# A change to a kernel

A Trainium2 kernel in Tile. Each change is traced through the code before it is run; then its result is given, and at the end why.

## The inputs

From the reference program:

~~~python
D_MODEL = 1024
BATCH = 1
SEQ = 512
DEPTH = 2
DEC_BATCH = 1
DEC_SEQ = 256
PAST_LEN = 128
GRID_W = 64
HEAD_DIM = 64
NA_HEADS = 8
NA_WIDTH = NA_HEADS * HEAD_DIM
NA_WIN_H_MAX = 8
NA_WIN_W = 16
GQA_Q_HEADS = 8
GQA_KV_HEADS = 2
GQA_Q_WIDTH = GQA_Q_HEADS * HEAD_DIM
GQA_KV_WIDTH = GQA_KV_HEADS * HEAD_DIM
ROPE_AXIS_DIM = HEAD_DIM // 2
ROPE_THETA = 10000.0
Q_BLOCK = 128
EPS = 1e-6
IN_SPLITS = (NA_WIDTH, NA_WIDTH, NA_WIDTH, NA_WIDTH,
             GQA_Q_WIDTH, GQA_KV_WIDTH, GQA_KV_WIDTH, GQA_Q_WIDTH,
             D_MODEL, D_MODEL)
D_IN = sum(IN_SPLITS)
kernel_name = "hybrid_natten_gqa_axial_encoder"
_drawn_inputs = setup_inputs
def setup_inputs(seed: int = 0) -> dict:
    key = jax.random.key(seed)
    ks = jax.random.split(key, 16)
    f32 = jnp.float32
    d = D_MODEL
    nrm = lambda k, shape: jax.random.normal(k, shape, dtype=f32)
    return {
        "x_prompt": nrm(ks[0], (BATCH, SEQ, d)),
        "x_sample": nrm(ks[1], (DEC_BATCH, DEC_SEQ, d)),
        "c_prompt": nrm(ks[2], (BATCH, d)),
        "c_sample": nrm(ks[3], (DEC_BATCH, d)),
        "norm_g": 1.0 + 0.02 * nrm(ks[4], (DEPTH, d)),
        "w_ada": nrm(ks[5], (DEPTH, d, 3 * d)) * (0.5 * d ** -0.5),
        "b_ada": 0.01 * nrm(ks[6], (DEPTH, 3 * d)),
        "w_in": nrm(ks[7], (DEPTH, d, D_IN)) * d ** -0.5,
        "b_gate": 0.01 * nrm(ks[8], (DEPTH, 2 * d)),
        "rpb": 0.02 * nrm(ks[9], (DEPTH, NA_HEADS, 2 * NA_WIN_H_MAX - 1, 2 * NA_WIN_W - 1)),
        "q_norm_g": 1.0 + 0.02 * nrm(ks[10], (DEPTH, HEAD_DIM)),
        "k_norm_g": 1.0 + 0.02 * nrm(ks[11], (DEPTH, HEAD_DIM)),
        "w_pa": nrm(ks[12], (DEPTH, NA_WIDTH, d)) * NA_WIDTH ** -0.5,
        "w_pb": nrm(ks[13], (DEPTH, GQA_Q_WIDTH, d)) * GQA_Q_WIDTH ** -0.5,
        "w_out": nrm(ks[14], (DEPTH, d, d)) * d ** -0.5,
        "final_g": 1.0 + 0.02 * nrm(ks[15], (d,)),
    }
def setup_inputs(seed=0):
    import zlib
    import numpy as np
    out = dict(_drawn_inputs(seed))
    spreads = {}
    factors = {'norm_g': 8.0,
     'b_ada': 8.0,
     'b_gate': 8.0,
     'rpb': 8.0,
     'q_norm_g': 8.0,
     'k_norm_g': 8.0,
     'final_g': 2.847}
    for name, (base, spread) in spreads.items():
        noise = np.random.default_rng([zlib.crc32(name.encode()), seed]).standard_normal(out[name].shape)
        drawn = base * np.exp(spread * noise) if base else spread * noise
        out[name] = __import__('jax').numpy.asarray(drawn.astype(out[name].dtype))
    for name, factor in factors.items():
        out[name] = (out[name] * factor).astype(out[name].dtype)
    return out
~~~

## The kernel

This version passes the check below. Parts that the changes do not touch are left out, as marked.

~~~python
from contextlib import ExitStack
import concourse.bass as bass
import concourse.tile as tile
from concourse import mybir
from concourse._compat import with_exitstack
F32 = mybir.dt.float32
F32R = mybir.dt.float32r
BF16 = mybir.dt.bfloat16
I32 = mybir.dt.int32
AF = mybir.ActivationFunctionType
ALU = mybir.AluOpType
AX = mybir.AxisListType
D = 1024
KC = 8
NP = 512
NS = 256
NT = NP + NS
DEPTH = 2
EPS = 1e-6
# ... lines 20 to 22 left out
def trunk(ctx: ExitStack, tc: tile.TileContext, xT, wst, wad, vec, gain, trig, mask, eye, rpb, yT):
    nc = tc.nc
    A, V, G, T, S = nc.scalar, nc.vector, nc.gpsimd, nc.tensor, nc.sync
    const = ctx.enter_context(tc.tile_pool(name="const", bufs=1))
    hidp = ctx.enter_context(tc.tile_pool(name="hidp", bufs=1))
    wp = ctx.enter_context(tc.tile_pool(name="wp", bufs=2))
    vp = ctx.enter_context(tc.tile_pool(name="vp", bufs=2))
    genp = ctx.enter_context(tc.tile_pool(name="genp", bufs=1))
    ppool = ctx.enter_context(tc.tile_pool(name="ppool", bufs=4))
    ptp = ctx.enter_context(tc.tile_pool(name="ptp", bufs=2))
    up = ctx.enter_context(tc.tile_pool(name="up", bufs=1))
    bmp = ctx.enter_context(tc.tile_pool(name="bmp", bufs=2))
    smp = ctx.enter_context(tc.tile_pool(name="smp", bufs=6))
    drp = ctx.enter_context(tc.tile_pool(name="drp", bufs=1, space=bass.MemoryType.DRAM))
    ps_acc = ctx.enter_context(tc.tile_pool(name="ps_acc", bufs=3, space=bass.MemoryType.PSUM))
    ps_s = ctx.enter_context(tc.tile_pool(name="ps_s", bufs=2, space=bass.MemoryType.PSUM))
    ps_t = ctx.enter_context(tc.tile_pool(name="ps_t", bufs=2, space=bass.MemoryType.PSUM))
    ps_o = ctx.enter_context(tc.tile_pool(name="ps_o", bufs=1, space=bass.MemoryType.PSUM))
    ident = const.tile([128, 128], F32, name="ident")
    ones = const.tile([128, 128], F32, name="ones")
    masks = const.tile([128, 4, 256], BF16, name="masks")
# ... lines 44 to 47 left out
    ada_t = {}
# ... lines 49 to 59 left out
    v_fg = vecs[:, 112:120]
    def pitch(ap):
        return ap.ap[0]
    def mm(out, lhsT, rhs, start, stop):
        T.matmul(out=out, lhsT=lhsT, rhs=rhs, start=start, stop=stop, skip_group_check=True)
    free = [f"g{i}" for i in range(NGEN)]
    owner = {}
    def galloc(shape, dtype, name):
        tag = free.pop(0)
        t = genp.tile(shape, dtype, tag=tag, name=name)
        owner[id(t)] = (tag, t)
        return t
    def gfree(t):
        tag, _ = owner.pop(id(t))
        free.append(tag)
    step_no = [0]
    later = {}
# ... lines 77 to 82 stand in the diff
    def defer(k, fn):
        later.setdefault(step_no[0] + k, []).append(fn)
    def run_later():
        for fn in later.pop(step_no[0], []):
            fn()
    def slot_one():
        for fn in slots.pop(0):
            fn()
    def step(fn):
# ... lines 92 to 97 stand in the diff
                credit[0] -= 1.0
                slot_one()
        else:
            credit[0] = 0.0
        if side:
            scredit[0] += srate[0]
# ... lines 104 to 108 left out
    def side_one():
        for fn in side.pop(0):
            fn()
    def flush_later():
        while later:
            step_no[0] += 1
            run_later()
    raws = {}
    wts = {}
    n_half = wst.shape[0]
    loaded = [0]
    def w_load(upto):
        while loaded[0] < min(upto, n_half):
            i = loaded[0]
            r = wp.tile([128, 1024], F32, tag="raw", name="raw")
            S.dma_start(out=r, in_=wst[i])
            raws[i] = r
            loaded[0] += 1
# ... lines 127 to 146 left out
        hi, lo = wts[name]
        r = raws.pop(i)
        rv = r.rearrange("p (k n) -> p k n", k=4)
        h = hi[:, 4 * k:4 * k + 4, :]
        A.activation(out=h, in_=rv, func=AF.Copy)
        V.tensor_sub(out=lo[:, 4 * k:4 * k + 4, :], in0=rv, in1=h.bitcast(F32))
        done_split[0] += 1
        w_load(i + 3)
    def need_split(name):
        a, n = chunk_of[name]
        while done_split[0] < a + n:
            split_one()
    def ahead(name, at):
        a, n = chunk_of[name]
        nxt = a + n
        if done_split[0] <= nxt + 1 and done_split[0] >= nxt and nxt < len(splits):
            nm = splits[nxt][0]
            nn = chunk_of[nm][1]
# ... lines 165 to 205 stand in the diff
        a = smp.tile([128, n], F32, tag=f"na{n}", name="na", bufs=1)
        V.tensor_scalar(out=y.bitcast(I32), in0=x.bitcast(I32), scalar1=1, scalar2=None,
                        op0=ALU.logical_shift_right)
        V.tensor_scalar(out=y.bitcast(I32), in0=y.bitcast(I32), scalar1=-1, scalar2=0x5F3759DF,
                        op0=ALU.mult, op1=ALU.add)
        for _ in range(3):
            V.scalar_tensor_tensor(out=a, in0=y, scalar=-0.5, in1=y, op0=ALU.mult, op1=ALU.mult)
# ... lines 213 to 245 stand in the diff
        key = ("shift", "a", "gate")[sec]
        dst = ada_t[l, key]
        cols, n = ada_cols.pop((l, sec))
        if n == 4:
            V.tensor_add(out=ada_sc, in0=cols[:, :, 0:2], in1=cols[:, :, 2:4])
            src = ada_sc
        else:
            src = cols[:, :, 0:2]
# ... lines 254 to 257 left out
        V.tensor_add(out=ada_sc, in0=src, in1=b)
# ... lines 259 to 265 left out
        A.activation(out=rows[0:n, :], in_=acc[0:n, :], func=AF.Copy)
# ... lines 267 to 274 left out
        V.tensor_copy(out=cols[:, 2 * i:2 * i + 2, 0:n], in_=pt[:, :, 0:n])
        if i == 3:
            ada_fin(l, sec)
    def ada_slots(l, sec, split, alloc, free_, ahead_):
        out = [[] for _ in range(16 + ahead_ + 4)]
        raw = {}
        hl = {}
        cell = {}
# ... lines 283 to 315 left out
        for k in range(16):
# ... lines 317 to 320 left out
            if k % 4 == 3:
                out[k + ahead_ + 1].append(lambda k=k: rows_(k // 4))
                out[k + ahead_ + 2].append(lambda k=k: col_(k // 4))
        return out
    def pool_alloc(kind, shape, dtype):
        if kind == "raw":
            return ppool.tile(shape, dtype, tag="p", name="adaraw")
# ... lines 328 to 356 stand in the diff
                        cur[b] = ps_acc.tile([128, 2, 256], F32, tag="acc", name="acct")
                    i = 2 * b + j // 2
                    for k in range(4 * (j % 2), 4 * (j % 2) + 4):
# ... lines 360 to 382 stand in the diff
                    def f(g=g, m=m, k0=k0, kk=kk):
# ... lines 384 to 406 stand in the diff
        base = v4[:, tiles]
        off = base.offset
# ... lines 409 to 411 left out
        src = acc.rearrange("p t (r e d) -> p (t r) e d", e=2, d=64)
        A.activation(out=hi_o, in_=src, func=AF.Copy)
        V.tensor_sub(out=lo_o, in0=src, in1=hi_o.bitcast(F32))
    def evac_q(Q, hp, src, sl, fold=False, scale=0.125):
# ... lines 416 to 434 left out
        A.activation(out=h, in_=src[p0:p0 + 64], func=AF.Copy)
        A.activation(out=Kh[p1:p1 + 64, sl], in_=src[p0:p0 + 64], func=AF.Copy)
        V.tensor_sub(out=Kl[p0:p0 + 64, sl], in0=src[p0:p0 + 64], in1=h.bitcast(F32))
        V.tensor_sub(out=Kl[p1:p1 + 64, sl], in0=src[p0:p0 + 64], in1=h.bitcast(F32))
    def evac_o(dst, hp, op, o, n):
        p0 = 64 * hp
        p1 = 64 - p0
        tmp = smp.tile([128, NP], F32, tag="otmp", name="otmp", bufs=1)
        A.activation(out=tmp[p0:p0 + 64, 0:n], in_=op[p1:p1 + 64, 0:n], func=AF.Copy, scale=0.5)
        V.scalar_tensor_tensor(out=dst[p0:p0 + 64, o:o + n], in0=op[p0:p0 + 64, 0:n], scalar=0.5,
                               in1=tmp[p0:p0 + 64, 0:n], op0=ALU.mult, op1=ALU.add)
    def evac_pt(t):
        h = ptp.tile([128, 2, 256], F32R, tag="pth", name="pth")
        lo = ptp.tile([128, 2, 256], F32R, tag="ptl", name="ptl")
        A.activation(out=h, in_=t, func=AF.Copy)
        V.tensor_sub(out=lo, in0=t, in1=h.bitcast(F32))
# ... lines 451 to 454 left out
        S.dma_start(out=U[:, 0:473], in_=bass.AP(base.tensor, base.offset + 236, [[15, 16], [1, 8], [1, 473]]))
        S.dma_start(out=U[:, 474:474 + 709], in_=bass.AP(base.tensor, base.offset, [[15, 32], [1, 4], [1, 709]]))
        bm = bmp.tile([128, 4, 256], F32, tag="bm", name="bm")
        pp = pitch(U)
        def pv(kc0, nk):
            return bass.AP(U.tensor, U.offset + 472 - 15 * kc0, [pp, [-15, nk], [-1, 8]])
# ... lines 461 to 469 left out
        G.tensor_copy(out=bm[:, 2, 160:256], in_=masks[:, 2, 160:256])
        add(bm[:, 3, 96:256], masks[:, 3, 96:256], sv(0, 40), 4)
        G.tensor_copy(out=bm[:, 3, 0:96], in_=masks[:, 3, 0:96])
        return bm
    def na_slots(l, h, base, Q, Kh, Kl, v4, dst, on_done, first):
        st = {}
        hp = h % 2
        hi4 = h % 4
        def at(k, fn):
            while len(slots_abs) <= base + k:
                slots_abs.append([])
            slots_abs[base + k].append(fn)
# ... lines 482 to 496 left out
        def bias_max(u):
            sp = st.pop(("s", u))
            P = ppool.tile([128, 2, 256], F32, tag="p", name="p")
            ss = smp.tile([128, 8], F32, tag="ss", name="ss")
            bm = st["bm"]
# ... lines 502 to 505 left out
            st["p", u] = (P, ss)
        def exps(u):
            P, ss = st["p", u]
            for j in range(2):
                A.activation(out=P[:, j, :], in_=P[:, j, :], func=AF.Exp, scale=-1.0,
                             bias=ss[:, j:j + 1], accum_out=ss[:, 2 + j:3 + j])
# ... lines 512 to 520 stand in the diff
            t = ps_t.tile([128, 2, 256], F32, tag="t", name="tp")
            if w == 2:
                for b in range(2):
                    for j in range(2):
                        T.transpose(t[:, b, 128 * j:128 * j + 128], p_of(4 + j, b), ident)
            else:
                for q in range(2):
                    blk = 2 * w + q
                    if blk in (0, 3):
                        src = p_of(0, 0 if blk == 0 else 1)
                        o = t[:, q, :]
                        T.transpose(bass.AP(o.tensor, o.offset, [pitch(o), [192, 2], [1, 64]]), src, ident)
                        T.transpose(t[:, q, 64:192], p_of(1 if blk == 0 else 3, 0 if blk == 0 else 1), ident)
                    else:
                        T.transpose(t[:, q, 0:128], p_of(blk, 1), ident)
                        T.transpose(t[:, q, 128:256], p_of(blk + 1, 0), ident)
            st["t", w] = t
        def ev(w):
            st["pt", w] = evac_pt(st.pop(("t", w)))
# ... lines 540 to 564 left out
        for u in range(3):
            at(u, lambda u=u: scores(u))
            at(u + 1, lambda u=u: bias_max(u))
            at(u + 2, lambda u=u: exps(u))
            at(u + 3, lambda u=u: norm(u))
        at(3, on_done)
        at(6, lambda: trans(0))
# ... lines 572 to 583 stand in the diff
        vi = 2 * (h // 4) + hp
        def at(k, fn):
            while len(slots_abs) <= base + k:
                slots_abs.append([])
            slots_abs[base + k].append(fn)
# ... lines 589 to 602 left out
            ss = smp.tile([128, 8], F32, tag="ss", name="gss")
# ... lines 604 to 609 left out
        def exps(i):
            sp, ss = st["s", i]
            P = ppool.tile([128, 512], F32, tag="p", name="gp")
            if i < 4:
                A.activation(out=P, in_=sp, func=AF.Exp, bias=ss[:, 0:1], accum_out=ss[:, 2:3])
            else:
                for j in range(2):
                    A.activation(out=P[:, 256 * j:256 * j + 256], in_=sp[:, 256 * j:256 * j + 256], func=AF.Exp,
                                 bias=ss[:, j:j + 1], accum_out=ss[:, 2 + j:3 + j])
            st["p", i] = P
        def norm(i):
            _, ss = st.pop(("s", i))
            P = st["p", i]
# ... lines 623 to 631 stand in the diff
                for j in range(2):
                    if half < 2:
                        b = 2 * w + q
                        src = st["p", 2 * half + j][:, 128 * b:128 * b + 128]
                    else:
                        src = st["p", 4][:, 256 * j + 128 * q:256 * j + 128 * q + 128]
                    T.transpose(t[:, q, 128 * j:128 * j + 128], src, ident)
            st["t", half, w] = t
        def ev(half, w):
            st["pt", half, w] = evac_pt(st.pop(("t", half, w)))
        def pv(half):
            o = ps_o.tile([128, NP], F32, tag="o", name="go")
            nb = 4 if half < 2 else 2
            n = 0
            for b in range(nb):
                for pt in st["pt", half, b // 2]:
                    mm(o[:, 0:256], vg[:, (b if half < 2 else 4 + b), vi, :], pt[:, b % 2, :], n == 0, n == 2 * nb - 1)
                    n += 1
# ... lines 650 to 677 stand in the diff
        n = len(slots_abs) if upto is None else min(upto, len(slots_abs))
        while pushed[0] < n:
            slots.append(slots_abs[pushed[0]])
            pushed[0] += 1
    pushed = [0]
    order = []
    for l in range(DEPTH):
        order += [("va", l, 0), ("va", l, 1)]
        order += [("pair", l, p) for p in range(4)]
        order += [("qb", l, 0), ("qb", l, 1), ("kvb", l)]
        order += [("za", l, 0), ("za", l, 1)]
        for i in range(4):
            order += [("ga", l, i), ("pa", l, i)]
# ... lines 691 to 697 stand in the diff
    todo = list(order)
    def nxt(name):
        assert todo.pop(0) == name, name
    with tc.manual_schedule():
        A.dma_start(out=vecs, in_=vec)
        A.dma_start(out=ident, in_=eye)
        V.memset(ones, 1.0)
# ... lines 705 to 711 stand in the diff
        V.tensor_scalar(out=cs, in0=u, scalar1=0.5, scalar2=None, op0=ALU.mult)
        c4 = cst[:, 0:32].rearrange("p (k f) -> p k f", f=4)
        csv = cs.rearrange("p (k g) -> p k g", g=2)
# ... lines 715 to 722 stand in the diff
            start[i + 16] += sl
        k = 0
# ... lines 725 to 757 stand in the diff
            slot_base = 0
            for p in range(4):
                nxt(("pair", l, p))
                Qs = [galloc([128, NT], F32R, "Q") for _ in range(2)]
                Khs = [galloc([128, NT], F32R, "Kh") for _ in range(2)]
                Kls = [galloc([128, NT], F32R, "Kl") for _ in range(2)]
# ... lines 764 to 788 left out
            for w in range(2):
                tb = galloc([128, 6, 2, 64], F32, "tab")
                for s in range(2):
                    V.tensor_mul(out=tb[:, :, s, :], in0=tr[:, :, s, :],
                                 in1=gn[:, 2 * w + s].unsqueeze(1).to_broadcast([128, 6, 64]))
                tabs.append(tb)
            gfree(gn)
            gfree(tr)
            GQ = [None] * 8
# ... lines 798 to 827 stand in the diff
                V.tensor_scalar(out=ss, in0=ss, scalar1=1.0 / 64, scalar2=EPS, op0=ALU.mult, op1=ALU.add)
# ... lines 829 to 840 stand in the diff
                cell = {}
                token_chunk(("qb", l, i), lambda b, acc: rope_evac(4, tabs[0], cell, b, acc))
                def fin():
                    cell["o"] = rope_finish(4, cell)
# ... lines 845 to 950 left out
            merged = {}
            rate[0] = len(slots) / 60.0
            for br, (gk, pk) in enumerate((("ga", "pa"), ("gb", "pb"))):
                if br == 1:
                    while slots:
                        slot_one()
                    rate[0] = 1.0
# ... lines 958 to 964 stand in the diff
                    nxt((gk, l, i))
                    ths = {}
                    def gev(m, g, ps, i=i, ths=ths):
                        c, n = RNG[g]
# ... lines 969 to 971 left out
                        A.activation(out=ths[m][:, c:c + n], in_=ps, func=AF.Tanh, scale=0.5,
                                     bias=bgh[:, bc:bc + 1])
                    feat_chunk((gk, l, i), hid, KC, gev)
                    nxt((pk, l, i))
                    def yev(m, g, ps, i=i, ths=ths):
# ... lines 977 to 981 left out
                        if g == 1:
                            if br == 0:
                                mrg[k] = t
                            else:
                                def fin():
# ... lines 987 to 997 stand in the diff
                                    gfree(t)
                                    merged[k] = (hi, lo)
                                defer(1 + m, fin)
                    feat_chunk((pk, l, i), oaz, 4, yev)
                flush_later()
                for hi, lo in oaz.values():
                    gfree(hi)
                    gfree(lo)
            xn_tiles = [vp.tile([128, 4, NT], F32, tag="v", name="xn") for _ in range(2)]
            xn = [xn_tiles[k // 4][:, k % 4, :] for k in range(KC)]
# ... lines 1008 to 1054 stand in the diff
    f = np.float32
    g = {k: np.asarray(v) for k, v in inputs.items()}
    def to_T(x, rows):
        cols = x.shape[0] // rows
        return x.reshape(rows, cols, D).transpose(1, 0, 2).reshape(rows * cols, D).T
    xT = np.concatenate([to_T(g["x_prompt"][0], 8), to_T(g["x_sample"][0], 4)], axis=1)
    w_in, w_ada = g["w_in"], g["w_ada"]
    offs = np.cumsum([0, 512, 512, 512, 512, 512, 128, 128, 512, 1024, 1024])
    qa, ka, va, za, qb, kb, vb, zb, ga, gb = [slice(offs[i], offs[i + 1]) for i in range(10)]
# ... lines 1064 to 1070 left out
    def cols(w, sl, i, n=256):
        return w[:, sl][:, n * i:n * i + n]
    st = []
    for l in range(DEPTH):
# ... lines 1075 to 1088 left out
            st += halves(cols(w, zb, i))
        for i in range(4):
            st += halves(cols(w, gb, i))
# ... lines 1092 to 1097 stand in the diff
        return v.reshape(-1, 128).T
    c = np.stack([g["c_prompt"][0], g["c_sample"][0]])
    cT = c.reshape(2, 8, 128).transpose(2, 1, 0).reshape(128, 16)
    vec = np.concatenate(
        [cT] + [col(g["norm_g"][l]) for l in range(DEPTH)] + [col(g["b_ada"][l]) for l in range(DEPTH)]
# ... lines 1103 to 1115 left out
    NEG = -1e30
    mask = np.full((128, 4, 256), NEG, dtype=f)
# ... lines 1118 to 1130 left out
    mask = mask.astype(ml_dtypes.bfloat16)
# ... lines 1132 to 1138 left out
def kernel(**inputs):
# ... lines 1140 to 1144 left out
    args = [
        nc.dram_tensor(f"in_{n}", arrays[n].shape, mybir.dt.from_np(arrays[n].dtype), kind="ExternalInput").ap()
        for n in _INS
    ]
    args.append(nc.dram_tensor("out_y", (D, NT), F32, kind="ExternalOutput").ap())
# ... lines 1150 to 1157 left out
~~~

## The check

Each version is built for the chip and then run in the instruction-level simulator with its race detector on. The run must end, and the outputs must be finite and agree with the reference within bounds. A version can fail by a data race, a semaphore race, a deadlock, NaN or inf, wrong values, a read of memory that it has not written, or a refusal by the build. The simulator fills memory that was never written with NaN and refuses most reads of bytes that still belong to an earlier tile. Tile gives a tile its slot at its first write; tiles of one tag take their slots in the order in which the code first writes them, while other ready work may be reordered; a deadlock over slots is found when the kernel is built. The race detector takes semaphore waits and drains, with what follows from them, as order. Queue order serves between TensorE's matmuls and transposes, except in the row-tile case below; on another engine it does not order a compute instruction's write after an earlier compute instruction's read, whatever the distance. It also counts as data races, when nothing orders them, two engines on one PSUM bank and 32-partition quadrant, reads included; two matmuls from different row tiles of one tiling mode into one bank and quadrant; and two Pool instructions in which different Q7 cores both read or both write the same 16 partitions, the cores being counted from each operand's start partition. A wait on an engine's compute instruction covers its earlier compute instructions. Most reads of SBUF or PSUM bytes last written under another tensor's name are refused, padding included.

## Change 1, to the kernel above

~~~diff
--- before.py
+++ after.py
@@ -77,6 +77,7 @@
     slots = []
     credit = [0.0]
     rate = [1.0]
+    chain = []
     side = []
     scredit = [0.0]
     srate = [0.5]
@@ -92,6 +93,9 @@
         fn()
         step_no[0] += 1
         run_later()
+        if chain:
+            for g_ in chain.pop(0):
+                g_()
         if slots:
             credit[0] += rate[0]
             while credit[0] >= 1.0 and slots:
@@ -165,41 +169,59 @@
             if done_split[0] < nxt + nn:
                 split_one()
     hid = {}
-    def make_hid(l, xs):
-        rb = rms_bc(xs)
-        pend = []
+    RNG = ((0, NP), (NP, NS))
+    def hid_k(l, g, k, x, rb, st):
+        o, n = RNG[g]
+        hi = hidp.tile([128, n], F32R, tag=f"hh{g}{k}", name=f"hh{g}{k}")
+        lo = hidp.tile([128, n], F32R, tag=f"hl{g}{k}", name=f"hl{g}{k}")
+        t1 = galloc([128, n], F32, "t1")
+        V.scalar_tensor_tensor(out=t1, in0=x[:, o:o + n], scalar=ada_t[l, "a"][:, k, g:g + 1],
+                               in1=rb, op0=ALU.mult, op1=ALU.mult)
+        A.activation(out=hi, in_=t1, func=AF.Identity, bias=ada_t[l, "shift"][:, k, g:g + 1])
+        hid[g, k] = (hi, lo)
+        st[k] = t1
+    def hid_lo(l, g, k, st):
+        t1 = st.pop(k)
+        hi, lo = hid[g, k]
+        V.scalar_tensor_tensor(out=lo, in0=t1, scalar=ada_t[l, "shift"][:, k, g:g + 1],
+                               in1=hi.bitcast(F32), op0=ALU.add, op1=ALU.subtract)
+        gfree(t1)
+    def hid_chain(l, g, xs):
+        cell = {}
+        st = {}
+        out = rms_chain(g, cell)
+        for k in range(KC + 1):
+            p = []
+            if k < KC:
+                p.append(lambda k=k: hid_k(l, g, k, xs[k], cell["rb"], st))
+            if k:
+                p.append(lambda k=k: hid_lo(l, g, k - 1, st))
+            out.append(p)
+        return out
+    def out_chain(g, xs):
+        cell = {}
+        o, n = RNG[g]
+        out = rms_chain(g, cell)
+        def piece(k):
+            y = galloc([128, n], F32, "y")
+            V.scalar_tensor_tensor(out=y, in0=xs[k][:, o:o + n], scalar=v_fg[:, k:k + 1],
+                                   in1=cell["rb"], op0=ALU.mult, op1=ALU.mult)
+            S.dma_start(out=yT[128 * k:128 * k + 128, o:o + n], in_=y)
+            gfree(y)
         for k in range(KC):
-            x = xs[k]
-            hi = hidp.tile([128, NT], F32R, tag=f"hh{k}", name=f"hh{k}")
-            lo = hidp.tile([128, NT], F32R, tag=f"hl{k}", name=f"hl{k}")
-            t1 = galloc([128, NT], F32, "t1")
-            for g, (o, n) in enumerate(((0, NP), (NP, NS))):
-                V.scalar_tensor_tensor(
-                    out=t1[:, o:o + n], in0=x[:, o:o + n], scalar=ada_t[l, "a"][:, k, g:g + 1],
-                    in1=rb[g], op0=ALU.mult, op1=ALU.mult)
-                A.activation(out=hi[:, o:o + n], in_=t1[:, o:o + n], func=AF.Identity,
-                             bias=ada_t[l, "shift"][:, k, g:g + 1])
-            pend.append((k, t1, hi, lo))
-            if len(pend) > 1:
-                hid_lo(l, *pend.pop(0))
-            hid[k] = (hi, lo)
-        hid_lo(l, *pend.pop(0))
-    def hid_lo(l, k, t1, hi, lo):
-        for g, (o, n) in enumerate(((0, NP), (NP, NS))):
-            V.scalar_tensor_tensor(
-                out=lo[:, o:o + n], in0=t1[:, o:o + n], scalar=ada_t[l, "shift"][:, k, g:g + 1],
-                in1=hi[:, o:o + n].bitcast(F32), op0=ALU.add, op1=ALU.subtract)
-        gfree(t1)
-    sq_state = {}
-    def sumsq_add(k, x):
+            out.append([lambda k=k: piece(k)])
+        return out
+    ssq = {}
+    def sumsq_add(k, x, g):
+        o, n = RNG[g]
         if k == 0:
-            a = galloc([128, NT], F32, "ssq")
-            sq_state["a"] = a
-            A.activation(out=a, in_=x, func=AF.Square)
+            a = galloc([128, n], F32, "ssq")
+            ssq[g] = a
+            A.activation(out=a, in_=x[:, o:o + n], func=AF.Square)
         else:
-            q = galloc([128, NT], F32, "sq")
-            A.activation(out=q, in_=x, func=AF.Square)
-            V.tensor_add(out=sq_state["a"], in0=sq_state["a"], in1=q)
+            q = galloc([128, n], F32, "sq")
+            A.activation(out=q, in_=x[:, o:o + n], func=AF.Square)
+            V.tensor_add(out=ssq[g], in0=ssq[g], in1=q)
             gfree(q)
     def newton(x, n):
         y = smp.tile([128, n], F32, tag=f"ny{n}", name="ny", bufs=1)
@@ -213,33 +235,27 @@
             V.tensor_mul(out=a, in0=a, in1=x)
             V.scalar_tensor_tensor(out=y, in0=a, scalar=1.5, in1=y, op0=ALU.add, op1=ALU.mult)
         return y
-    fill = []
-    def filler(n):
-        for _ in range(n):
-            if fill:
-                for fn in fill.pop(0):
-                    fn()
-    def rms_bc(xs):
-        acc = sq_state.pop("a")
-        filler(3)
-        ps = ps_t.tile([128, 6], F32, tag="t", name="ssps")
-        for i in range(6):
-            mm(ps[:, i:i + 1], acc[:, 128 * i:128 * i + 128], ones[:, 0:1], i == 0, i == 5)
-        filler(5)
-        ms = smp.tile([128, 6], F32, tag="ms", name="ms")
-        V.tensor_scalar(out=ms, in0=ps, scalar1=1.0 / D, scalar2=EPS, op0=ALU.mult, op1=ALU.add)
-        gfree(acc)
-        r = newton(ms, 6)
-        dg = galloc([128, 6, 128], F32, "dg")
-        rb = [ps_s.tile([128, NP], F32, tag="s", name="rbp"), ps_s.tile([128, NS], F32, tag="s", name="rbs")]
-        V.tensor_mul(out=dg, in0=ident.unsqueeze(1).to_broadcast([128, 6, 128]),
-                     in1=r.unsqueeze(2).to_broadcast([128, 6, 128]))
-        filler(3)
-        for i in range(6):
-            o = rb[0][:, 128 * i:128 * i + 128] if i < 4 else rb[1][:, 128 * i - 512:128 * i - 384]
-            mm(o, ones, dg[:, i, :], i in (0, 4), i in (3, 5))
-        gfree(dg)
-        return rb
+    def rms_chain(g, cell):
+        o, n = RNG[g]
+        nt = n // 128
+        def a_():
+            acc = ssq.pop(g)
+            ps = ps_t.tile([128, nt], F32, tag="t", name="ssps")
+            for i in range(nt):
+                mm(ps[:, i:i + 1], acc[:, 128 * i:128 * i + 128], ones[:, 0:1], i == 0, i == nt - 1)
+            gfree(acc)
+            cell["ps"] = ps
+        def b_():
+            ms = smp.tile([128, nt], F32, tag="ms", name="ms")
+            V.tensor_scalar(out=ms, in0=cell["ps"], scalar1=1.0 / D, scalar2=EPS, op0=ALU.mult, op1=ALU.add)
+            cell["r"] = newton(ms, nt)
+        def c_():
+            rb = ps_s.tile([128, n], F32, tag="s", name="rb")
+            r = cell["r"]
+            for i in range(nt):
+                mm(rb[:, 128 * i:128 * i + 128], r[:, i:i + 1].to_broadcast([128, 128]), ident, i == 0, i == nt - 1)
+            cell["rb"] = rb
+        return [[a_], [b_], [c_]]
     ada_idx = {}
     ada_cols = {}
     def ada_fin(l, sec):
@@ -328,29 +344,33 @@
         return ptp.tile(shape, dtype, tag="pth" if kind == "hi" else "ptl", name="adasplit")
     def gen_alloc(kind, shape, dtype):
         return galloc(shape, dtype, "ada" + kind)
-    def token_chunk(name, evac, kouter=False):
+    def token_chunk(name, evac, banks=(0, 1, 2), kouter=False, keep=False):
         need_split(name)
-        hi, lo = wts.pop(name)
+        hi, lo = wts[name]
+        if not keep:
+            wts.pop(name)
         def mms(out, i, k, st):
-            hh, hl = hid[k]
+            hh, hl = hid[i // 4, k]
+            i = i % 4
             sl = slice(128 * i, 128 * i + 128)
             mm(out, hh[:, sl], hi[:, k, :], st, False)
             mm(out, hh[:, sl], lo[:, k, :], False, False)
             mm(out, hl[:, sl], hi[:, k, :], False, k == KC - 1)
         if kouter:
-            accs = [ps_acc.tile([128, 2, 256], F32, tag="acc", name="acct") for _ in range(3)]
+            accs = {b: ps_acc.tile([128, 2, 256], F32, tag="acc", name="acct") for b in banks}
             for k in range(KC):
                 def f(k=k):
-                    for i in range(6):
-                        mms(accs[i // 2][:, i % 2, :], i, k, k == 0 and i % 2 == 0)
-                        if k == KC - 1 and i % 2 == 1:
-                            evac(i // 2, accs[i // 2])
+                    for b in banks:
+                        for j in range(2):
+                            mms(accs[b][:, j, :], 2 * b + j, k, k == 0 and j == 0)
+                        if k == KC - 1:
+                            evac(b, accs[b])
                     if k in (2, 4):
                         ahead(name, k)
                 step(f)
             return
         cur = {}
-        for b in range(3):
+        for b in banks:
             for j in range(4):
                 def f(b=b, j=j):
                     if j == 0:
@@ -360,23 +380,29 @@
                         mms(cur[b][:, j // 2, :], i, k, k == 0 and j == 0)
                     if j == 3:
                         defer(2, lambda: evac(b, cur[b]))
-                    if b == 0 and j == 2 or b == 1 and j == 1:
+                    if b == banks[0] and j == 2 or b == banks[1 % len(banks)] and j == (1 if len(banks) > 1 else 3):
                         ahead(name, j)
                 step(f)
-    def feat_chunk(name, src, nk, evac, ksteps=2):
+    def feat_chunk(name, src, nk, evac, ksteps=2, groups=(0, 1), keep=False, sep=False):
         need_split(name)
-        hi, lo = wts.pop(name)
+        hi, lo = wts[name]
+        if not keep:
+            wts.pop(name)
         cur = {}
         per = ksteps
         def mms(out, m, g, k, st):
-            xh, xl = src[k]
-            sl = slice(0, NP) if g == 0 else slice(NP, NT)
+            if src is hid:
+                xh, xl = hid[g, k]
+                sl = slice(0, RNG[g][1])
+            else:
+                xh, xl = src[k]
+                sl = slice(0, NP) if g == 0 else slice(NP, NT)
             ms = slice(128 * m, 128 * m + 128)
             mm(out, hi[:, k, ms], xh[:, sl], st, False)
             mm(out, hi[:, k, ms], xl[:, sl], False, False)
             mm(out, lo[:, k, ms], xh[:, sl], False, k == nk - 1)
         cnt = [0]
-        for g in range(2):
+        for g in groups:
             for m in range(2):
                 kk = per * (1 + g)
                 for k0 in range(0, nk, kk):
@@ -384,23 +410,26 @@
                         if k0 == 0:
                             if g == 0:
                                 cur[m, 0] = ps_acc.tile([128, NP], F32, tag="acc", name="accp")
+                            elif sep:
+                                cur[m, 1] = ps_acc.tile([128, NS], F32, tag="acc", name="accs")
                             elif m == 0:
                                 s_ = ps_acc.tile([128, 2, NS], F32, tag="acc", name="accs")
                                 cur[0, 1] = s_[:, 0, :]
                                 cur[1, 1] = s_[:, 1, :]
                         for k in range(k0, k0 + kk):
-                            mms(cur[m, g], m, g, k, k == 0 and (g == 0 or m == 0))
+                            mms(cur[m, g], m, g, k, k == 0 and (g == 0 or sep or m == 0))
                         if k0 + kk == nk:
                             if g == 0:
                                 defer(2, lambda: evac(m, 0, cur[m, 0]))
+                            elif sep:
+                                defer(2 if m == 0 else 1, lambda: evac(m, 1, cur[m, 1]))
                             elif m == 1:
                                 defer(2, lambda: evac(0, 1, cur[0, 1]))
                                 defer(2, lambda: evac(1, 1, cur[1, 1]))
                         cnt[0] += 1
-                        if cnt[0] in (3, 6):
+                        if cnt[0] in ((3, 6) if len(groups) == 2 else (3, 5) if groups[0] == 0 else (2, 3)):
                             ahead(name, k0)
                     step(f)
-    RNG = ((0, NP), (NP, NS))
     def evac_v(v4, b, acc):
         tiles = slice(2 * b, 2 * b + 2)
         vv = v4[:, tiles].rearrange("p t (r e) (u d) -> p (t r) (e u) d", e=2, u=2)
@@ -512,9 +541,7 @@
         def norm(u):
             P, ss = st["p", u]
             V.reciprocal(out=ss[:, 4:6], in_=ss[:, 2:4])
-            for j in range(2):
-                V.tensor_scalar(out=P[:, j, :], in0=P[:, j, :], scalar1=ss[:, 4 + j:5 + j], scalar2=None,
-                                op0=ALU.mult)
+            G.tensor_mul(out=P, in0=P, in1=ss[:, 4:6].unsqueeze(2).to_broadcast([128, 2, 256]))
         def p_of(i, b):
             return st["p", i // 2][0][:, i % 2, 128 * b:128 * b + 128]
         def trans(w):
@@ -572,12 +599,12 @@
         at(7, lambda: ev(0))
         at(7, lambda: trans(1))
         at(8, lambda: ev(1))
-        at(9, pv_p)
-        at(9, lambda: trans(2))
-        at(10, lambda: evac_o(dst, hp, st.pop("o"), 0, NP))
-        at(10, lambda: ev(2))
-        at(12, pv_s)
-        at(13, lambda: evac_o(dst, hp, st.pop("o"), NP, NS))
+        at(10, pv_p)
+        at(10, lambda: trans(2))
+        at(11, lambda: evac_o(dst, hp, st.pop("o"), 0, NP))
+        at(11, lambda: ev(2))
+        at(13, pv_s)
+        at(14, lambda: evac_o(dst, hp, st.pop("o"), NP, NS))
     def gqa_slots(base, h, Q, Kh, Kl, vg, dst, on_done):
         st = {}
         hp = h % 2
@@ -623,9 +650,8 @@
             n = 1 if i < 4 else 2
             w = 512 // n
             V.reciprocal(out=ss[:, 4:4 + n], in_=ss[:, 2:2 + n])
-            for j in range(n):
-                V.tensor_scalar(out=P[:, w * j:w * j + w], in0=P[:, w * j:w * j + w],
-                                scalar1=ss[:, 4 + j:5 + j], scalar2=None, op0=ALU.mult)
+            pv_ = P.rearrange("p (a b) -> p a b", a=n)
+            G.tensor_mul(out=pv_, in0=pv_, in1=ss[:, 4:4 + n].unsqueeze(2).to_broadcast([128, n, w]))
         def trans(half, w):
             t = ps_t.tile([128, 2, 256], F32, tag="t", name="gtp")
             for q in range(2):
@@ -650,28 +676,28 @@
             st["o", half] = o
         def ov(half):
             evac_o(dst, hp, st.pop(("o", half)), 256 * half, 256)
-        for i, k in enumerate((0, 1, 2, 3, 8)):
+        for i, k in enumerate((0, 2, 4, 6, 8)):
             at(k, lambda i=i: scores(i))
             at(k + 1, lambda i=i: rowmax(i))
             at(k + 2, lambda i=i: exps(i))
             at(k + 3, lambda i=i: norm(i))
-        at(10, on_done)
-        at(6, lambda: trans(0, 0))
-        at(7, lambda: ev(0, 0))
-        at(7, lambda: trans(0, 1))
-        at(8, lambda: ev(0, 1))
-        at(9, lambda: pv(0))
-        at(10, lambda: ov(0))
-        at(9, lambda: trans(1, 0))
-        at(10, lambda: ev(1, 0))
-        at(10, lambda: trans(1, 1))
-        at(11, lambda: ev(1, 1))
-        at(13, lambda: pv(1))
-        at(14, lambda: ov(1))
-        at(13, lambda: trans(2, 0))
-        at(14, lambda: ev(2, 0))
-        at(16, lambda: pv(2))
-        at(17, lambda: ov(2))
+        at(9, on_done)
+        at(7, lambda: trans(0, 0))
+        at(8, lambda: ev(0, 0))
+        at(8, lambda: trans(0, 1))
+        at(9, lambda: ev(0, 1))
+        at(11, lambda: pv(0))
+        at(12, lambda: ov(0))
+        at(11, lambda: trans(1, 0))
+        at(12, lambda: ev(1, 0))
+        at(12, lambda: trans(1, 1))
+        at(13, lambda: ev(1, 1))
+        at(15, lambda: pv(1))
+        at(16, lambda: ov(1))
+        at(15, lambda: trans(2, 0))
+        at(16, lambda: ev(2, 0))
+        at(18, lambda: pv(2))
+        at(19, lambda: ov(2))
     bms = {}
     slots_abs = []
     def push_slots(upto=None):
@@ -691,7 +717,7 @@
         order += [("zb", l, 0), ("zb", l, 1)]
         for i in range(4):
             order += [("gb", l, i), ("pb", l, i)]
-        order += [("wo", l, i) for i in range(4)]
+        order += [("wo", l, i) for i in range(4)] + [("wor", l, i) for i in range(2)]
     for nm in order:
         plan_chunk(nm, 1 if nm[0] in ("pa", "pb") else 2)
     assert pos[0] == n_half, (pos[0], n_half)
@@ -705,7 +731,9 @@
         V.memset(cst.bitcast(F32), 0.0)
         xs_tiles = [vp.tile([128, 4, NT], F32, tag="v", name="x0") for _ in range(2)]
         xs = [xs_tiles[k // 4][:, k % 4, :] for k in range(KC)]
-        A.dma_start(out=masks, in_=mask)
+        for i in range(2):
+            A.dma_start(out=xs_tiles[i][:, :, 0:NP],
+                        in_=xT[512 * i:512 * i + 512, 0:NP].rearrange("(k p) n -> p k n", p=128))
         th, u, cs = csil[:, 0], csil[:, 1], csil[:, 2]
         A.activation(out=th, in_=v_c(), func=AF.Tanh, scale=0.5)
         V.scalar_tensor_tensor(out=u, in0=th, scalar=1.0, in1=v_c(), op0=ALU.add, op1=ALU.mult)
@@ -715,8 +743,8 @@
         V.tensor_copy(out=c4[:, :, 0:2], in_=csv)
         V.tensor_sub(out=c4[:, :, 2:4], in0=csv, in1=c4[:, :, 0:2].bitcast(F32))
         V.tensor_scalar(out=bgh, in0=vecs[:, 80:112], scalar1=0.5, scalar2=None, op0=ALU.mult)
-        start = ada_slots(0, 1, False, gen_alloc, gfree, 8)
-        more = ada_slots(0, 0, False, gen_alloc, gfree, 8)
+        start = ada_slots(0, 1, True, gen_alloc, gfree, 6)
+        more = ada_slots(0, 0, True, gen_alloc, gfree, 6)
         for i, sl in enumerate(more):
             while len(start) <= i + 16:
                 start.append([])
@@ -725,33 +753,48 @@
         for i, sl in enumerate(start):
             for fn in sl:
                 fn()
-            if i == 4:
-                A.dma_start(out=xs_tiles[0], in_=xT[0:512].rearrange("(k p) n -> p k n", p=128))
-            if i == 12:
-                A.dma_start(out=xs_tiles[1], in_=xT[512:1024].rearrange("(k p) n -> p k n", p=128))
-            if i >= 14 and i % 2 == 0 and k < KC:
-                sumsq_add(k, xs[k])
+            if i >= 4 and i % 2 == 0 and k < KC:
+                sumsq_add(k, xs[k], 0)
                 k += 1
+        w_load(2)
+        for i in range(2):
+            A.dma_start(out=xs_tiles[i][:, :, NP:NT],
+                        in_=xT[512 * i:512 * i + 512, NP:NT].rearrange("(k p) n -> p k n", p=128))
+        A.dma_start(out=masks, in_=mask)
+        need_split(("va", 0, 0))
+        hc = hid_chain(0, 0, xs)
+        for sl in hc[0:5]:
+            for fn in sl:
+                fn()
+        chain.extend(hc[5:])
         side.extend(ada_slots(0, 2, True, pool_alloc, lambda t: None, 3))
+        srate[0] = 0.7
         xd = None
         for l in range(DEPTH):
-            w_load(1)
-            need_split(("va", l, 0))
-            make_hid(l, xs)
-            while fill:
-                filler(1)
             v4s = {}
-            def va(i, kouter):
+            def va(i):
                 nxt(("va", l, i))
                 cell = {}
                 def evv(b, acc):
                     if not cell:
                         cell[0] = vp.tile([128, 6, 4, 128], F32R, tag="v", name="v4")
+                        v4s[i] = cell[0]
                     evac_v(cell[0], b, acc)
-                token_chunk(("va", l, i), evv, kouter)
-                v4s[i] = cell[0]
-            va(0, True)
-            va(1, False)
+                return evv
+            e0 = va(0)
+            if l == 0:
+                token_chunk(("va", l, 0), e0, banks=(0, 1), kouter=True, keep=True)
+                for k in range(KC):
+                    sumsq_add(k, xs[k], 1)
+                for sl in hid_chain(0, 1, xs):
+                    for fn in sl:
+                        fn()
+            else:
+                token_chunk(("va", l, 0), e0, banks=(0, 1), keep=True)
+            token_chunk(("va", l, 0), e0, banks=(2,))
+            e1 = va(1)
+            token_chunk(("va", l, 1), e1)
+            flush_later()
             oa = {}
             slots_abs.clear()
             pushed[0] = 0
@@ -798,30 +841,22 @@
             GK = []
             def rope_evac(nh, tab, cell, b, acc):
                 w = 64 * nh
-                src = acc[:, :, 0:w].rearrange("p t (h d) -> p t h d", d=64)
+                src = acc[:, :, 0:w]
                 if not cell:
-                    cell["r"] = [galloc([128, 3, 256], F32, "rr") for _ in range(2 if nh == 4 else 1)]
+                    cell["r"] = [galloc([128, 2, w], F32, "rr") for _ in range(3)]
                     cell["ss"] = smp.tile([128, 6, nh], F32, tag=f"qss{nh}", name="qss", bufs=2)
-                r, ss = cell["r"], cell["ss"]
-                t1 = galloc([128, 2, nh, 64], F32, "rt1")
-                t2 = galloc([128, 2, nh, 64], F32, "rt2")
+                r, ss = cell["r"][b], cell["ss"]
                 sq = galloc([128, 2, nh, 64], F32, "rsq")
-                A.activation(out=sq, in_=src, func=AF.Square)
-                for j in range(2):
-                    i = 2 * b + j
-                    cb = tab[:, i, 0, :].unsqueeze(1).to_broadcast([128, nh, 64])
-                    V.tensor_mul(out=t1[:, j], in0=src[:, j], in1=cb)
-                    for e in range(2):
-                        sb = tab[:, i, 1, 32 * e:32 * e + 32].unsqueeze(1).to_broadcast([128, nh, 32])
-                        V.tensor_mul(out=t2[:, j, :, 32 * e:32 * e + 32], in0=src[:, j, :, 32 - 32 * e:64 - 32 * e],
-                                     in1=sb)
-                    per = 256 // w * 3
-                    dst = r[i // 3][:, i % 3, :] if nh == 4 else r[0][:, i // 2, w * (i % 2):w * (i % 2) + w]
-                    G.tensor_add(out=dst, in0=t1[:, j].rearrange("p h d -> p (h d)"),
-                                 in1=t2[:, j].rearrange("p h d -> p (h d)"))
+                A.activation(out=sq, in_=src.rearrange("p t (h d) -> p t h d", d=64), func=AF.Square)
+                A.activation(out=r, in_=src, func=AF.Copy)
                 V.tensor_reduce(out=ss[:, 2 * b:2 * b + 2, :], in_=sq, axis=AX.X, op=ALU.add)
-                gfree(t1)
-                gfree(t2)
+                rv = r.rearrange("p t (h d) -> p t h d", d=64)
+                for e in range(2):
+                    sb = tab[:, 2 * b:2 * b + 2, 1, 32 * e:32 * e + 32].unsqueeze(2).to_broadcast([128, 2, nh, 32])
+                    G.tensor_mul(out=sq[:, :, :, 32 * e:32 * e + 32], in0=rv[:, :, :, 32 - 32 * e:64 - 32 * e], in1=sb)
+                cb = tab[:, 2 * b:2 * b + 2, 0, :].unsqueeze(2).to_broadcast([128, 2, nh, 64])
+                G.tensor_mul(out=rv, in0=rv, in1=cb)
+                G.tensor_add(out=rv, in0=rv, in1=sq)
                 gfree(sq)
             def rope_finish(nh, cell):
                 r, ss = cell["r"], cell["ss"]
@@ -829,12 +864,10 @@
                 y = newton(ss.rearrange("p t h -> p (t h)"), 6 * nh)
                 yv = y.rearrange("p (t h) -> p t h", h=nh)
                 out = []
-                for i in range(6):
-                    w = 64 * nh
-                    dst = r[i // 3][:, i % 3, :] if nh == 4 else r[0][:, i // 2, w * (i % 2):w * (i % 2) + w]
-                    dv = dst.rearrange("p (h d) -> p h d", d=64)
-                    V.tensor_mul(out=dv, in0=dv, in1=yv[:, i, :].unsqueeze(2).to_broadcast([128, nh, 64]))
-                    out.append(dst)
+                for b in range(3):
+                    rv = r[b].rearrange("p t (h d) -> p t h d", d=64)
+                    V.tensor_mul(out=rv, in0=rv, in1=yv[:, 2 * b:2 * b + 2, :].unsqueeze(3).to_broadcast([128, 2, nh, 64]))
+                    out += [r[b][:, 0, :], r[b][:, 1, :]]
                 return out
             def qb(i):
                 nxt(("qb", l, i))
@@ -958,7 +991,7 @@
                     oaz = {}
                     zchunk("zb", ob, None)
                     if l + 1 < DEPTH:
-                        for s_ in (1, 0):
+                        for s_ in (1, 0, 2):
                             side.extend(ada_slots(l + 1, s_, True, pool_alloc, lambda t: None, 3))
                         srate[0] = len(side) / 100.0
                 for i in range(4):
@@ -987,11 +1020,14 @@
                                     a = mrg.pop(k)
                                     G.tensor_add(out=t, in0=t, in1=a)
                                     gfree(a)
-                                    if k >= 6:
-                                        hi = hidp.tile([128, NT], F32R, tag=f"hh{k}", name="mh")
-                                        lo = hidp.tile([128, NT], F32R, tag=f"hl{k}", name="ml")
+                                    if k == 6:
+                                        hi = bmp.tile([128, NT], F32R, tag="bm", name="mh")
+                                        lo = bmp.tile([128, NT], F32R, tag="bm", name="ml")
                                     else:
-                                        hi = galloc([128, NT], F32R, "mh")
+                                        if k == 7:
+                                            hi = up.tile([128, NT], F32R, tag="u", name="mh")
+                                        else:
+                                            hi = galloc([128, NT], F32R, "mh")
                                         lo = galloc([128, NT], F32R, "ml")
                                     A.activation(out=hi, in_=t, func=AF.Copy)
                                     V.tensor_sub(out=lo, in0=t, in1=hi.bitcast(F32))
@@ -1008,47 +1044,54 @@
             xdn = drp.tile([D, NT], F32, name=f"xd{l}")
             xsrc = xT if l == 0 else xd
             res = {}
-            def ld(k):
-                if k < KC:
-                    res[k] = galloc([128, NT], F32, "res")
-                    S.dma_start(out=res[k], in_=xsrc[128 * k:128 * k + 128, :])
+            seq = [(k, 0) for k in range(KC)] + [(k, 1) for k in (4, 5, 6, 7, 0, 1, 2, 3)]
+            pos_of = {kg: (n if n < KC else n - KC) for n, kg in enumerate(seq)}
+            def ld(n):
+                if n < len(seq):
+                    k, g = seq[n]
+                    c, w = RNG[g]
+                    res[k, g] = galloc([128, w], F32, "res")
+                    S.dma_start(out=res[k, g], in_=xsrc[128 * k:128 * k + 128, c:c + w])
             ld(0)
             ld(1)
+            def wev(m, g, ps, i):
+                c, n = RNG[g]
+                k = 2 * i + m
+                V.scalar_tensor_tensor(out=xn[k][:, c:c + n], in0=ps, scalar=ada_t[l, "gate"][:, k, g:g + 1],
+                                       in1=res[k, g], op0=ALU.mult, op1=ALU.add)
+                gfree(res.pop((k, g)))
+                sumsq_add(pos_of[k, g], xn[k], g)
+                if l + 1 < DEPTH:
+                    S.dma_start(out=xdn[128 * k:128 * k + 128, c:c + n], in_=xn[k][:, c:c + n])
+                ld(pos_of[k, g] + 2 + 8 * g)
             for i in range(4):
                 nxt(("wo", l, i))
-                def wev(m, g, ps, i=i):
-                    c, n = RNG[g]
-                    k = 2 * i + m
-                    V.scalar_tensor_tensor(out=xn[k][:, c:c + n], in0=ps, scalar=ada_t[l, "gate"][:, k, g:g + 1],
-                                           in1=res[k][:, c:c + n], op0=ALU.mult, op1=ALU.add)
-                    if g == 1:
-                        gfree(res.pop(k))
-                        sumsq_add(k, xn[k])
-                        if l + 1 < DEPTH:
-                            S.dma_start(out=xdn[128 * k:128 * k + 128, :], in_=xn[k])
-                        ld(k + 2)
-                feat_chunk(("wo", l, i), merged, KC, wev)
+                feat_chunk(("wo", l, i), merged, KC, lambda m, g, ps, i=i: wev(m, g, ps, i), groups=(0,),
+                           keep=i >= 2)
+            def post_p():
+                chain.extend(hid_chain(l + 1, 0, xn) if l + 1 < DEPTH else out_chain(0, xn))
+            defer(3, post_p)
+            for i in (2, 3, 0, 1):
+                nm = ("wo" if i >= 2 else "wor", l, i)
+                if i < 2:
+                    nxt(nm)
+                feat_chunk(nm, merged, KC, lambda m, g, ps, i=i: wev(m, g, ps, i), groups=(1,), sep=True)
+            while side:
+                side_one()
             flush_later()
+            while chain:
+                for fn in chain.pop(0):
+                    fn()
             for k, (hi, lo) in merged.items():
                 if k < 6:
                     gfree(hi)
+                if k != 6:
                     gfree(lo)
-            while side:
-                side_one()
-            if l + 1 < DEPTH:
-                fill.extend(ada_slots(l + 1, 2, False, gen_alloc, gfree, 10))
-                for _ in range(10):
-                    filler(1)
             xs = xn
             xd = xdn
-        rb = rms_bc(xs)
-        for k in range(KC):
-            y = galloc([128, NT], F32, "y")
-            for g, (c, n) in enumerate(RNG):
-                V.scalar_tensor_tensor(out=y[:, c:c + n], in0=xs[k][:, c:c + n], scalar=v_fg[:, k:k + 1],
-                                       in1=rb[g], op0=ALU.mult, op1=ALU.mult)
-            S.dma_start(out=yT[128 * k:128 * k + 128, :], in_=y)
-            gfree(y)
+            for sl in (hid_chain(l + 1, 1, xn) if l + 1 < DEPTH else out_chain(1, xn)):
+                for fn in sl:
+                    fn()
 def _layout(inputs):
     import ml_dtypes
     import numpy as np
@@ -1092,6 +1135,7 @@
             st += halves(g["w_pb"][l][:, 256 * i:256 * i + 256])
         for i in range(4):
             st += halves(g["w_out"][l][:, 256 * i:256 * i + 256])
+        st += st[-8:-4]
     wst = np.stack(st)
     wad = w_ada.reshape(DEPTH, 4, 2, 128, 3, 4, 256).transpose(0, 4, 5, 1, 3, 2, 6).reshape(DEPTH, 3, 16, 128, 2, 256)
     def col(v):
~~~

### Trace

1. Inventory, in order.
- `chain = []` and its pop in `step`: one group of closures per step.
- `hid_k`/`hid_lo`: hidden state split into tags `hh{g}{k}`, `hl{g}{k}`, widths 512 and 256, plus a genp `t1`.
- `sumsq_add` per group; `rms_chain` replaces `rms_bc` (ps_t `[128, nt]`, ps_s `rb`, broadcast r as stationary operand).
- `token_chunk`: `banks`, `keep`. `feat_chunk`: `groups`, `keep`, `sep`, new `ahead` counts.
- `norm` in both attentions moves to G; slots for pv and GQA are shifted.
- `order` gains `("wor", l, i)`, and `_layout` appends `st[-8:-4]`.
- Start-up: x is loaded in two column ranges, masks later, ada with split True.
- Rope: three `[128, 2, w]` tiles, products on G.
- Merged k=6 moves to `bm`, the hi of k=7 to `u`. Output projection: group 0 for chunks 0..3, then group 1 in order 2, 3, 0, 1.

2. Do the group index and token tile agree? In `mms`, `hid[i // 4, k]` followed by `i = i % 4` sends tiles 0..3 to group 0 and 4, 5 to group 1 at columns 0 and 128 of a 256-wide tile. Bank 2 holds tiles 4 and 5. Feature chunks whose `src is hid` use `slice(0, RNG[g][1])`. Each index stays within its tile.

3. Does the new broadcast give r in every row? `mm(rb[...], r[:, i:i+1].to_broadcast([128,128]), ident, ...)` computes lhsT.T @ rhs: out[m, n] = sum over p of r[p] * I[p, n] = r[n]. Both operands are in SBUF and the output is in PSUM. Group 0 writes 512 fp32, exactly one bank; start holds only at i=0, and the later columns, whose bits that start cleared, overwrite. Values are right.

4. Is every x column present before it is squared? Group 0 columns are loaded ahead of `sumsq_add(k, xs[k], 0)`. Columns 512..767 are loaded before `sumsq_add(k, xs[k], 1)`. The first use of `hid[1, k]` is `banks=(2,)`, which comes after `hid_chain(0, 1, xs)` has been run through. At l=0, hc has 3+9=12 entries; five run directly, so k=0 and the hi of k=1 of hid are emitted. The kouter step for k runs before its pop of `chain`: step k=0 reads hid 0, then entry 5 emits the hi of hid 2 and the lo of hid 1; step 2 needs hid 2, already emitted; step 7 needs hid 7, its hi emitted after step 5 and its lo after step 6. Every read follows its writer.

5. Residuals: `seq` has 16 pairs; positions 8..15 are k = 4,5,6,7,0,1,2,3 for group 1. Group 0 position 0 calls ld(2), position 7 calls ld(9); group 1 position 0 calls ld(10), the last calls ld(17), skipped. `sumsq_add(pos_of...)` starts at 0 for (0,0) and for (4,1), the first of each group. Chunk order 2, 3, 0, 1 matches.

6. Layout: w_out gives 4 chunks of 2 halves, 8 entries; `st[-8:-4]` are chunks 0 and 1, matching `wor` 0 and 1, and the count agrees with two halves each.

7. G norm: `G.tensor_mul(out=P, in0=P, in1=ss[...])` has SBUF operands only, starting at partition 0, so each Q7 core keeps its own 16 partitions. In rope, r is first copied out of PSUM by A, so G touches no PSUM. Does sq get overwritten while V reduces it? That is a write by G after a read by V, across engines, tracked by tile accesses. It closes.

8. GQA P slots: P of i=0..4 are first written at slots 2, 4, 6, 8, 10; the fifth takes the slot of P 0, last read by trans(0,0) and trans(0,1) at 7 and 8. No cycle inside one head. Head spacing is left out.

9. Weight tiles, the keep path. `wp` is opened with `bufs=2`. The tile() lines of hi and lo are among lines 127 to 146, left out; no other count is printed. For `va`, the first call keeps chunk va0 and `ahead` splits va1: two chunks live. The second call pops va0, and its `ahead` finds `done_split` = nxt+2, so it splits nothing. Two slots suffice.

10. The same count for wo. With halves numbered from wo0 = 0: wo0 0,1; wo1 2,3; wo2 4,5; wo3 6,7; wor0 8,9; wor1 10,11. During wo2 group 0, `ahead` splits 6 and 7 into the slots of wo1, already finished. Live: wo2 (kept), wo3. Then wo3 group 0 has 8 steps, and `cnt[0] in (3, 5)` calls `ahead`. There nxt = 8 and done_split = 8, so `done_split[0] <= nxt + 1 and done_split[0] >= nxt` holds, and `split_one()` runs for half 8, the first half of wor0. That starts a third hi and a third lo while wo2 and wo3 are both live.

11. Could wo2 be released by then? Its group 1 use is `for i in (2, 3, 0, 1)` with nm `("wo", l, 2)`, and `wts[name]` is read by matmuls written after all of wo3 group 0. A tile's release depends on all accessors, so the new hi must wait for those matmuls.

12. Can PE reach them with the split blocked? `tc.manual_schedule()` encloses this code, so A stops at `A.activation(out=h, in_=rv, func=AF.Copy)` and V at the following `V.tensor_sub`, both written at step 3 of wo3. The evacuations of wo3 m=0 (deferred from step 4 to after step 6) and of m=1 are on V, behind that sub. PE needs ps_acc slots, three in all: wo3 m=0, wo3 m=1, and with `sep` wo2 group 1 m=0. The fourth, wo2 group 1 m=1, needs a slot that only V's evacuation frees. V waits for A, A for the wo2 release, and that release for the matmuls of m=1. The ring closes.

13. Would reordering A or V help? The lo tile of wor0 also needs wo2's lo slot. Tiles of one tag are written in code order, and nothing lets wo2's later reads pass the missing bank while V holds its order. Only a third slot for hi and lo would avoid it. The choice to keep exactly two chunks and reload the other two as `wor` fits two slots.

14. Remaining: merged k=6 takes both `bm` slots and k=7 the `u` slot, after attention is done, and k < 6 frees hi while k != 6 frees lo. The side work for layer 1 has about 69 slots at `len(side)/100` per step; gb, pb and wo group 0 give 72 + 32 = 104 steps, so shift and a exist before `post_p`.

15. Weighing: arithmetic, indices and G operands hold. The one fault met is the prefetch of wor0 in wo3 group 0 with wo2 kept. With `wp` at two slots it is certain on every schedule and should be found at build. The doubt is the left-out tile() line, which might give a larger count. Forecast: a slot deadlock.

Verdict before the run: it deadlocks (chance of passing: 30 in 100).

### Result

The version deadlocked.

~~~text
DeadlockException: Deadlock detected!
Tile adaraw_916 (needed by I-917, InstDMACopy from kernel.py::302) is waiting for a slot of tag 'p' of pool 'ppool' (bufs=4); all of that tag's slots are held by adaraw_698, adaraw_727, adaraw_767, adaraw_882.
Tile v4_748 (needed by I-749, InstActivation from kernel.py::442) is waiting for a slot of tag 'v' of pool 'vp' (bufs=2); all of that tag's slots are held by x0_119, x0_120.
If the tiles on a line above must be live at the same time, raise bufs= for their tag or give some of them another tag.
  line 1194, in kernel: with tile.TileContext(nc) as tc:
~~~

## Trying a fix

The `v4` line is the root: `v4_748` needs one of two `vp` slots of tag `v`, both held by `x0_119` and `x0_120`. At l=0 the change calls `evac_v` at k=7 of `token_chunk` for banks (0, 1), yet writes `sumsq_add(k, xs[k], 1)` and `hid_chain(0, 1, xs)`, which still read both x0 tiles, afterwards. A waits at the first `v4` write, ahead of its own Squares. The `adaraw_916` line, four `ppool` slots held, likely follows from splits stuck behind A. Both evacuations must follow the x0 reads; their two accumulators can stay in PSUM, and no space is added. Steps 10 to 12 name the like slip: wo3 group 0 splits wor0 before kept wo2's last readers. With two weight slots, likely from `wp`, it would deadlock next, so that prefetch moves to wo3 group 1.

~~~diff
--- before.py
+++ after.py
@@ -428,5 +428,5 @@
                                 defer(2, lambda: evac(1, 1, cur[1, 1]))
                         cnt[0] += 1
-                        if cnt[0] in ((3, 6) if len(groups) == 2 else (3, 5) if groups[0] == 0 else (2, 3)):
+                        if not (keep and name[2] == 3) and cnt[0] in ((3, 6) if len(groups) == 2 else (3, 5) if groups[0] == 0 else (2, 3)):
                             ahead(name, k0)
                     step(f)
@@ -784,5 +784,6 @@
             e0 = va(0)
             if l == 0:
-                token_chunk(("va", l, 0), e0, banks=(0, 1), kouter=True, keep=True)
+                held = []
+                token_chunk(("va", l, 0), lambda b, acc: held.append((b, acc)), banks=(0, 1), kouter=True, keep=True)
                 for k in range(KC):
                     sumsq_add(k, xs[k], 1)
@@ -790,4 +791,6 @@
                     for fn in sl:
                         fn()
+                for b, acc in held:
+                    e0(b, acc)
             else:
                 token_chunk(("va", l, 0), e0, banks=(0, 1), keep=True)
~~~

After the patch every x0 reader is written before the first `v4` write, so A can pass. Two of three `ps_acc` slots stay held meanwhile; the chain uses `ps_t` and `ps_s`, and bank 2 takes the third. The wor0 split comes once wo2's last matmuls are written, so two weight slots suffice. No space is added. The risk is a further fault, in left-out slot users or in the Pool products, that the early deadlock hid; a pass is likelier than not. Chance of passing: 72 in 100.

The patched version passed the check.

The run confirms that the patched version builds, runs and matches the reference; it was not run on a chip. It cures the slot ring: every x0 reader is now written before the evacuations of banks 0 and 1. It gives up their place before the group 1 chain and keeps two accumulators held. The guard on wo3 rests on left-out weight tile lines, and no run tested it alone.

## Why change 1 failed

Under `tc.manual_schedule()` an engine keeps the written order, so, where all slots of the tag are held, a first write that waits for one must not stand ahead of last readers on that engine of every one of the slot holders. The message supplies the holders and the waiting write; the code supplies the order.

The earlier passing kernel ran `make_hid(l, xs)` for both groups before any `va` chunk, so the x tiles had no readers left when the first `v4` was written.

On a chip. The build stops while the instructions are being ordered, so no program exists and nothing reaches a chip.

The trace in hindsight. The forecast was right, but by a wrong cause: steps 9 to 13 blame weight slots, resting on the left-out hi/lo tile() line, and step 4 followed `hid` without counting tag "v". Step 12, "to after step 6": `defer(2, ...)` at step 4 runs after step 5. Step 13, "Only a third slot for hi and lo would avoid it": the patched version's `not (keep and name[2] == 3)` would avoid it too, by withholding the `wor` split in wo3 group 0. Step 15, "The one fault met": the slot ring over tag "v" was missed. Step 15, "it is certain on every schedule": the ring of step 12 closes only while V keeps the written order, since the evacuations of wo3 do not themselves need the wor0 split. The wo3 ring stays unproven: no run reached it without the guard.

To carry over. When a change moves some readers of a tile behind a later chunk, count the slots of that tile's tag at every first write in between, and check whether the remaining readers sit behind that write on the same in-order engine, or wait for it through another engine.
